# A change to a kernel

A Trainium2 kernel in raw Bass. Each change is traced through the code before it is run; then its result is given, and at the end why.

## The inputs

From the reference program:

~~~python
D_MODEL = 1024
BATCH = 1
SEQ = 256
DEPTH = 1
CHUNK = 64
EPS = 1e-6
D_CONV = D_MODEL
CONV_K = 31
SSM_EXPAND = 2
D_INNER = SSM_EXPAND * D_MODEL
SSM_HEADDIM = 64
SSM_HEADS = D_INNER // SSM_HEADDIM
SSM_GROUPS = 4
SSM_HPG = SSM_HEADS // SSM_GROUPS
SSM_STATE = 128
SSM_CONV_K = 4
N_BRANCHES = 2
IN_GLU = 2 * D_CONV
IN_Z = D_INNER
IN_XBC = D_INNER + 2 * SSM_GROUPS * SSM_STATE
IN_DT = SSM_HEADS
IN_GATE = N_BRANCHES * D_MODEL
D_IN_PROJ = IN_GLU + IN_Z + IN_XBC + IN_DT + IN_GATE
MOE_GROUPS = 8
MOE_EXPERTS_PER_GROUP = 8
N_EXPERTS = MOE_GROUPS * MOE_EXPERTS_PER_GROUP
MOE_TOP_K = 2
D_FF_EXPERT = D_MODEL // 2
MOE_BLOCK = 128
DEPTH_2 = 2
MLA_HEADS = 8
MLA_NOPE = 64
MLA_ROPE = 32
MLA_QK = MLA_NOPE + MLA_ROPE
MLA_V = 64
MLA_Q_RANK = 384
MLA_KV_RANK = 256
ROPE_BASE = 10000.0
Q_BLOCK = 128
GLA_HEADS = 4
GLA_DK = 64
GLA_DV = 128
GLA_GATE_RANK = 16
GLA_TAU = 16.0
GLA_CHUNK = 64
S5_CH = 512
S5_GROUP = 16
S5_GROUPS = S5_CH // S5_GROUP
S5_STATE = 64
def setup_inputs(seed=0):
    out = dict(first_inputs(seed))
    for name, value in second_inputs(seed + 1).items():
        if name != "x":
            out[name + "_2"] = value
    return out
def setup_inputs(seed=0):
    import zlib
    import numpy as np
    out = dict(_drawn_inputs(seed))
    spreads = {}
    factors = {'norm1_g': 7.474,
     'cv_dw_b': 8.0,
     'cv_ln_g': 8.0,
     'cv_ln_b': 8.0,
     'ssm_conv_b': 8.0,
     'd_skip': 99.575,
     'ssm_norm_g': 8.0,
     'b_grp': 8.0,
     'b_er': 7.026,
     'norm1_g_2': 2.864,
     'mla_q_norm_g_2': 8.0,
     'mla_kv_norm_g_2': 8.0,
     'mla_q_head_g_2': 8.0,
     'mla_k_head_g_2': 8.0,
     'gla_b_gate_2': 2.951,
     'gla_out_g_2': 5.898,
     's5_lam_re_2': 64.0,
     's5_lam_im_2': 16.573,
     's5_b_re_2': 31.744,
     's5_b_im_2': 31.768,
     's5_c_re_2': 32.36,
     's5_c_im_2': 32.544,
     's5_log_dt_2': 21.202,
     's5_b_glu_2': 58.622,
     'gate_b_2': 8.0,
     'norm2_g_2': 4.143}
    for name, (base, spread) in spreads.items():
        noise = np.random.default_rng([zlib.crc32(name.encode()), seed]).standard_normal(out[name].shape)
        drawn = base * np.exp(spread * noise) if base else spread * noise
        out[name] = jnp.asarray(drawn.astype(out[name].dtype))
    for name, factor in factors.items():
        out[name] = (out[name] * factor).astype(out[name].dtype)
    return out
~~~

## The kernel

This version passes the check below. Parts that the changes do not touch are left out, as marked.

~~~python
from contextlib import ExitStack
import numpy as np
import concourse.bass as bass
from concourse import mybir
F32 = mybir.dt.float32
I32 = mybir.dt.int32
U32 = mybir.dt.uint32
F32R = mybir.dt.float32r
ALU = mybir.AluOpType
ACT = mybir.ActivationFunctionType
AX = mybir.AxisListType
D = 1024
T = 256
NK = D // 128
NSLOT = 6
# ... lines 16 to 33 left out
CONST = [("ident", 128), ("ones", 128), ("amask", 128), ("lmask", 128), ("before", 128), ("iota", 256), ("upto", 64),
         ("kthr", 8), ("shift", 1), ("m64", 64), ("first", 2), ("id32", 32), ("cos", 32), ("sin", 32)]
ROWS = [("brt", 72), ("qhg0", 96), ("khg0", 96), ("qhg1", 96), ("khg1", 96)]
def offsets(table):
    at, out = 0, {}
    for name, width in table:
        out[name] = (at, width)
        at += width
    return out, at
AFTER = {
# ... lines 44 to 50 stand in the diff
    "gqk": ("mod", 12), "h_mid": ("mu", 1), "h_out": ("n1_scaled", 8), "head_sum": ("pads", 2), "hid_low": ("rest", 1), "hid_sq": ("taps", 8), "hid_sum": ("cs_parts", 1),
    "inner": ("ut", 8), "ket": ("uc_low", 8), "latent": ("uc_unit", 8), "mg": ("weighed", 32), "mg_low": ("xdt", 8), "n_low": ("y", 16),
    "n_mid": ("yc", 8), "neg_max": ("yc_low", 8), "oa": ("yz", 16), "ob": ("z_low", 8), "oc": ("zn", 16), "nl": ("eps", 2), "w_low": ("eps", 10), "outer": ("eps", 24),
}
class Line:
    def __init__(self, e, sem):
        self.e, self.sem, self.count, self.last = e, sem, {}, None
    def after(self, *results):
        for r in results:
# ... lines 60 to 64 left out
    def done(self, ins, sem=None):
# ... lines 66 to 85 left out
class Kernel:
    def __init__(self, nc, ctx, a, out):
        self.nc, self.ctx, self.a, self.out = nc, ctx, a, out
        self.sems = {}
        self.pb = [ctx.enter_context(nc.psum_tensor(f"pb{i}", [128, 512], F32)) for i in range(8)]
# ... lines 91 to 94 left out
        self.par_t, self.const_t, self.rows_t = self.sb("par", [128, pn]), self.sb("const", [128, cn]), self.sb("rows", [128, rn])
        self.par = lambda name: self.par_t[:, po[name][0]:po[name][0] + po[name][1]]
# ... lines 97 to 102 left out
        with ExitStack() as first:
            self.ring = first.enter_context(nc.sbuf_tensor("ring", [128, NSLOT, 4096], F32))
            self.ar = first.enter_context(nc.sbuf_tensor("ar", [128, 93, 256], F32))
# ... lines 106 to 112 left out
        self.held, self.bank = {}, {}
    def sb(self, name, shape, dt=F32):
        return self.ctx.enter_context(self.nc.sbuf_tensor(name, shape, dt))
    def s(self, name):
        name = AFTER[name][0] if name in AFTER else name
        if name not in self.sems:
            self.sems[name] = self.ctx.enter_context(self.nc.semaphore(f"s_{name}"))
        return self.sems[name]
    def at(self, name, n):
        return self.s(name), AFTER[name][1] + n if name in AFTER else n
    def tiles(self, at, n):
        return self.ar[:, at:at + n, :]
    def flat(self, at, n):
        return self.ar[:, :, :].rearrange("p a b -> p (a b)")[:, at * 256:at * 256 + n]
    def scratch(self, at, n):
        return self.ring[:, :, :].rearrange("p s n -> p (s n)")[:, 4 * 4096 + at * 256:4 * 4096 + at * 256 + n]
    def slot(self, i, shape):
        n = 1
        for d in shape[1:]:
            n *= d
        dst = self.ring[0:shape[0], i, 0:n]
        return dst.rearrange("p (k n) -> p k n", k=shape[1]) if len(shape) == 3 else dst
    def turn(self, e, out, x, n=128):
        return e.transpose(out, x, self.con("ident")[0:n, 0:n])
    def group(self, e, out, pairs):
        for i, (l, r) in enumerate(pairs):
# ... lines 139 to 150 left out
def token_sum(k, e, g, r, first, last):
    e.wait_ge(*k.at("square", g + 1))
    if first:
        e.wait_ge(*k.at("root", r))
    for tt in range(2):
        ins = e.matmul(k.pb[SUMS][:, tt:tt + 1], k.tiles(85 + g % 2, 1)[:, 0, 128 * tt:128 * tt + 128], k.con("ones")[:, 0:1],
                       start=(first and tt == 0), stop=(last and tt == 1))
    ins.then_inc(k.s("squared_sum"), 1)
def square_sum(k, e, g, r, first, last):
    e.wait_ge(*k.at("square", g + 1))
    if first and r:
        e.wait_ge(*k.at("root", r))
    e.matmul(k.pb[SUMS][:, 0:T], k.con("ones"), k.tiles(85 + g % 2, 1)[:, 0, :], start=first, stop=last).then_inc(k.s("squared_sum"), 1)
# ... lines 164 to 168 left out
def inverse_square(k, o, l):
    o.e.wait_ge(*k.at("squared_sum", SQ[f"mid{l}"] + 8))
    inv = k.tiles(88, 1)[:, 0, :]
    o.done(o.after().tensor_scalar(inv, k.pb[SUMS][:, 0:T], 1.0 / D, k.eps, ALU.mult, ALU.add), k.s("mid_mean"))
    o.done(o.after().reciprocal(inv, inv), k.s("mid_inverse"))
# ... lines 174 to 203 left out
AFTER.update({f"layer_slot{i}": (f"slot{i}", 16 * len(LOADS[i::4])) for i in range(4)})
# ... lines 205 to 212 left out
def mixer_slot(k, e, what, i, shape):
    n = LOADS.index((what, i))
    e.wait_ge(*k.at(f"slot{n % 4}", 16 * (n // 4 + 1)))
    return k.slot(n % 4, shape)
def mixer_sp(k, e):
    a, w_in = k.a, k.a["w_in"]
    e.dma_start(k.par_t[:, :], a["par"]).then_inc(k.s("par"), 16)
    e.dma_start(k.h[:, :, :], a["xT"].rearrange("(k p) n -> p k n", p=128)).then_inc(k.s("x"), 16)
    e.dma_start(k.const_t[:, :], a["const"]).then_inc(k.s("const"), 16)
    for n, (what, i) in enumerate(LOADS):
# ... lines 223 to 227 left out
        e.dma_start(k.slot(n % 4, [128, 8, wide]), w_tile(w, 0, 8, c0, c0 + wide)).then_inc(k.s(f"slot{n % 4}"), 16)
    for n, (what, i) in enumerate(TAIL_LOADS):
        if n < 2:
            e.wait_ge(*mixer_used(k, *last_in_slot(n)))
        else:
            e.wait_ge(*k.at("low", 2 * n - 2))
        src = {"cv": lambda: w_tile(a["w_cv_out"], 0, 8, 512 * i, 512 * i + 512),
               "ssm": lambda: w_tile(a["w_ssm_out"], 0, 16, 256 * i, 256 * i + 256),
               "mix": lambda: w_tile(a["w_mix_out"], 0, 8, 512 * i, 512 * i + 512)}[what]()
        e.dma_start(k.slot(n % 2, [128, 16, 256] if what == "ssm" else [128, 8, 512]), src).then_inc(k.s(f"raw{n % 2}"), 16)
    e.wait_ge(*k.at("mm_tail", 8))
    e.dma_start(k.flat(33, 576).rearrange("p (k n) -> p k n", n=72), a["w_rt"].rearrange("(k p) n -> p k n", p=128)).then_inc(k.s("w_rt"), 16)
class Mix:
    def __init__(self, k):
        self.n1, self.uc, self.xa, self.z, self.g = k.tiles(0, 8), k.tiles(8, 8), k.tiles(16, 24), k.tiles(40, 16), k.tiles(56, 16)
        self.ut = k.flat(72, 8 * 286).rearrange("p (b n) -> p b n", b=8)
        self.xt = k.flat(81, 3 * 259).rearrange("p (b n) -> p b n", b=3)
# ... lines 245 to 260 left out
def both_halves(k, low, high):
    first, second = (low, high) if low < high else (high, low)
    return k.act[:, first:second + 1:second - first, :]
def wide_product(k, e, b, wl, wh, both, xh, first, last):
    p = k.pb[b][:, :].rearrange("p (a n) -> p a n", a=2)
    if not last:
        e.matmul(p, wh, both, start=first, stop=False)
# ... lines 268 to 270 left out
def split_parts(k, j):
    i = LOADS.index(SPLIT[j]) % 4
    low, high = (k.raw[:, i, :] if i < 2 else k.parts[:, i - 2, :]), k.parts[:, 2 + j % 2, :]
    return k.slot(i, [128, 8, 512]), low.rearrange("p (k n) -> p k n", k=8), high.rearrange("p (k n) -> p k n", k=8)
def split_high(k, o, j, half):
    raw, low, high = split_parts(k, j)
    n = LOADS.index(SPLIT[j])
    o.e.wait_ge(*k.at(f"slot{n % 4}", 16 * (n // 4 + 1)))
# ... lines 279 to 282 left out
    o.done(o.e.activation(high[:, 4 * half:4 * half + 4, :], raw[:, 4 * half:4 * half + 4, :], ACT.Copy), k.s("w_high"))
def split_low(k, o, j, half):
    raw, low, high = split_parts(k, j)
    o.e.wait_ge(*k.at("w_high", 2 * j + half + 1))
    s = slice(4 * half, 4 * half + 4)
    o.done(o.e.tensor_tensor(low[:, s, :], raw[:, s, :], high[:, s, :].bitcast(F32), ALU.subtract), k.s("w_low"))
def halves(k, j, shape):
    n = shape[0] * shape[1]
    return [k.parts[:, 2 - 2 * (j % 2) + i, 0:n].rearrange("p (k n) -> p k n", k=shape[0]) for i in range(2)]
# ... lines 292 to 300 left out
def ada_columns(k, e, ring, blk):
    b = ring.take(("mod", blk))
    e.wait_ge(*k.at("ada_row", blk + 1))
    for i in range(2):
        ins = e.matmul(k.pb[b][:, i:4:2], k.scratch(17, 256)[:, 128 * i:128 * i + 128], k.con("first"), start=True, stop=True)
    ins.then_inc(k.s("ada_columns"), 1)
    ring.until(b, *k.at("mod", blk + 1))
def mixer_pe(k, e, emptied):
    m_ = Mix(k)
    n1, uc, xa, z = m_.n1, m_.uc, m_.xa, m_.z
    ring = Ring(e, [0, 1, 2, 3, 4, 5, 6], k.bank, emptied)
    e.wait_ge(*k.at("const", 16))
# ... lines 313 to 322 left out
    def projection(what, blk, i):
# ... lines 324 to 330 left out
        if (what, blk) not in SPLIT:
            return product(name, mixer_slot(k, e, what, blk, [128, 8, 512]) if i == 0 else k.slot(LOADS.index((what, blk)) % 4, [128, 8, 512]), 128 * i)
# ... lines 333 to 335 left out
        c = slice(128 * i, 128 * i + 128)
        for kt in range(8):
# ... lines 338 to 359 left out
    b, ins = product(("dt", 0), mixer_slot(k, e, "dt", 0, [128, 8, 128]), 0)
# ... lines 361 to 363 left out
    def filler():
# ... lines 365 to 370 left out
        else:
            w = k.slot(LOADS.index(("f", n // 4)) % 4, [128, 8, 512])
        b, ins = product(("f", n), w, 128 * (n % 4))
# ... lines 374 to 379 left out
    for i, x in enumerate((m_.dt[0:32, 0:128], m_.dt[0:32, 128:256], m_.cs[0:32, 0:128], m_.cs[0:32, 128:256], m_.rest)):
        ins = k.turn(e, k.pb[b][:, 32 * i:32 * i + 32], x, 32)
# ... lines 382 to 417 left out
    def group_sum(m):
# ... lines 419 to 421 left out
    for p in range(PAIRS + 1):
# ... lines 423 to 432 left out
        if p >= 2:
            group_sum(p - 2)
# ... lines 435 to 439 left out
    group_sum(PAIRS - 1)
# ... lines 441 to 447 left out
    def halved_product(n, w, c0, x, kt, late):
# ... lines 449 to 456 left out
        ins.then_inc(k.s("mm_tail"), 1)
# ... lines 458 to 462 left out
    for j in range(8):
        e.wait_ge(*k.at("low", 2 * j + 2))
# ... lines 465 to 486 left out
    b = ring.take(("const", 0))
    e.matmul(k.pb[b][:, 0:72], k.con("ones"), moe.const, start=True, stop=True).then_inc(k.s("mm_rt"), 1)
# ... lines 489 to 494 left out
def mixer_ac(k, e, o):
    m_ = Mix(k)
    n1, uc, xa, z, g = m_.n1, m_.uc, m_.xa, m_.z, m_.g
    e.wait_ge(*k.at("par", 16))
    e.wait_ge(*k.at("eps", 2))
    o.done(o.after().activation(k.sc, k.par("c"), ACT.Silu), k.s("silu_c"))
# ... lines 501 to 518 left out
        for half in range(2):
# ... lines 520 to 529 left out
    for half in range(2):
        split_high(k, o, 3, half)
    sw = k.par("sw").rearrange("p (m j) -> p m j", j=4)
    for m in range(24):
# ... lines 534 to 542 left out
        o.done(e.activation(xa[:, m, :], acc, ACT.Identity, scale=sw[:, m, 3:4], bias=k.par("sb")[:, m:m + 1]), k.s("xt"))
# ... lines 544 to 548 left out
    o.done(o.after().activation(m_.ex, m_.ex, ACT.Exp, scale=-1.0))
    o.done(o.after().activation(m_.ea, k.par("alog"), ACT.Exp))
    o.done(o.after().activation(m_.ex, m_.ex, ACT.Ln, bias=1.0), k.s("ln1p"))
# ... lines 552 to 617 left out
    for m in range(8):
        e.wait_ge(*k.at("uc_unit", m + 1))
        o.done(e.activation(uc[:, m, :], uc[:, m, :], ACT.Silu, scale=k.par("lng")[:, m:m + 1], bias=k.par("lnb")[:, m:m + 1]))
# ... lines 621 to 637 left out
def tail_high(k, o, j):
    shape = tail_shape(j)
    slot, landed = tail_raw(j)
    raw, (low, high) = k.slot(slot, [128] + shape), halves(k, j, shape)
    o.e.wait_ge(*k.at(f"raw{slot}", landed))
    if j >= 2:
        o.e.wait_ge(*k.at("mm_tail", TAIL_GROUPS[j - 2]))
# ... lines 645 to 650 left out
    s = shape[0] // 2
    for i in range(2):
        o.done(o.e.activation(high[:, s * i:s * i + s, :], raw[:, s * i:s * i + s, :], ACT.Copy), k.s("high"))
def tail_low(k, o, j):
    shape = tail_shape(j)
    raw, (low, high) = k.slot(tail_raw(j)[0], [128] + shape), halves(k, j, shape)
    s = shape[0] // 2
    for i in range(2):
        o.e.wait_ge(*k.at("high", 2 * j + i + 1))
        o.done(o.e.tensor_tensor(low[:, s * i:s * i + s, :], raw[:, s * i:s * i + s, :], high[:, s * i:s * i + s, :].bitcast(F32), ALU.subtract), k.s("low"))
def mixer_ve(k, e, o):
# ... lines 662 to 669 left out
    def ada_add(blk):
        e.wait_ge(*k.at("ada_columns", blk + 1))
        c0 = 4 * blk
        o.done(o.after().tensor_tensor(k.mod[:, c0:c0 + 4], k.pb[k.bank["mod", blk]][:, 0:4], k.par("bada")[:, c0:c0 + 4], ALU.add), k.s("mod"))
    e.wait_ge(*k.at("par", 16))
    for blk in range(4):
        ada_add(blk)
    o.done(o.after().scalar_tensor_tensor(m_.g1, k.mod[:, 8:16], 1.0, k.par("n1g"), ALU.add, ALU.mult))
# ... lines 678 to 685 left out
        for half in range(2):
            split_low(k, o, j, half)
    cw = k.par("cw").rearrange("p (m j) -> p m j", j=31)
    taps, ready, made = [0], [0], {}
    def run_taps(n):
        for _ in range(min(n, ready[0] - taps[0])):
            pair, t = divmod(taps[0], 62)
# ... lines 693 to 695 left out
            if j == 0:
                made[m] = o.done(e.tensor_scalar(uc[:, m, :], ut[:, m, 0:T], cw[:, m, 0:1], k.par("cb")[:, m:m + 1], ALU.mult, ALU.add))
# ... lines 698 to 715 left out
    sw = k.par("sw").rearrange("p (m j) -> p m j", j=4)
# ... lines 717 to 734 left out
    o.done(o.after().tensor_scalar(dt, k.pb[k.bank["dt", 0]][:, 0:T], k.par("dtb"), None, ALU.add), k.s("dt"))
# ... lines 736 to 738 left out
    for i in range(2):
        s = slice(128 * i, 128 * i + 128)
# ... lines 741 to 766 left out
    def gather(m):
        e.wait_ge(*k.at("mixed", 2 * m + 2))
        t = o.done(e.scalar_tensor_tensor(xa[:, m, :], xa[:, m, :], k.par("dsk")[:, m:m + 1], k.pb[k.bank["y", m]][:, 0:T], ALU.mult, ALU.add), k.s("y"))
# ... lines 770 to 772 left out
    def norm(grp):
# ... lines 774 to 777 left out
        for i in range(4):
            m = 4 * grp + i
            o.done(e.scalar_tensor_tensor(z[:, m, :], z[:, m, :], k.par("sng")[:, m:m + 1], inv, ALU.mult, ALU.mult), k.s("zn"))
# ... lines 781 to 823 left out
    for j in range(8):
        if j == 6:
            yc_low(7)
            o.done(e.scalar_tensor_tensor(g2, k.mod[:, 32:40], 1.0, k.par("n2g"), ALU.add, ALU.mult))
        if j == 7:
            e.wait_ge(*k.at("w_rt", 16))
            t = o.done(e.tensor_scalar(moe.const, moe.wr[:, 0, :], k.mod[:, 24:25], None, ALU.mult))
            for i in range(1, 8):
                t = o.done(o.after(t).scalar_tensor_tensor(moe.const, moe.wr[:, i, :], k.mod[:, 24 + i:25 + i], moe.const, ALU.mult, ALU.add),
# ... lines 833 to 835 left out
        for n in range(TAIL_GROUPS[j - 1] if j else 0, TAIL_GROUPS[j]):
            acc = k.pb[k.bank["tail", n]][:, 0:T]
            e.wait_ge(*k.at("mm_tail", n + 1))
# ... lines 839 to 849 left out
def mixer_po(k, e):
    e.wait_ge(*k.at("mod", 4))
    e.dma_start(k.rows_t[:, :], k.a["rows"].partition_broadcast(128).squeeze(1)).then_inc(k.s("rows"), 16)
    e.wait_ge(*k.at("mod", 8))
    e.wait_ge(*k.at("rows", 16))
    e.dma_start(k.shift.rearrange("(m q) -> q m", q=128), k.mod[:, 24:32], allow_slow_non_contiguous=True).then_inc(k.s("rows"), 16)
    e.wait_ge(*k.at("rows", 32))
    e.dma_start(k.misc[:, 208:216], k.shift.rearrange("(p k) -> p k", k=8)).then_inc(k.s("rows"), 16)
class Moe:
    def __init__(self, k):
        self.nt = k.flat(8, 2048).rearrange("p (t n) -> p t n", t=2)
        self.wr = k.flat(33, 576).rearrange("p (k n) -> p k n", n=72)
        self.at, self.f = 0, k.flat(38, 1280)
# ... lines 863 to 866 left out
        self.neg, self.ssum, self.gif, self.eif, self.eif2, self.dv, self.ex = (self.new(2) for _ in range(7))
# ... lines 868 to 870 left out
        self.asg = pair(64)
        self.cnt, self.nb, self.bend, self.bs = (self.new(1)[0:64, :] for _ in range(4))
        self.over, self.cmp, self.dg = self.new(8)[0:64, :], self.new(NMORE)[0:64, :], self.new(64)[0:64, :]
        self.pos, self.far, self.base, self.first = (pair(2) for _ in range(4))
        self.hg = k.tiles(24, 8)
        self.const, self.brt = self.ppr[:, 0, :, :].rearrange("p j n -> p (j n)")[:, 0:72], self.oh[:, 0, :, :].rearrange("p j n -> p (j n)")[:, 0:72]
        self.rl = k.flat(20, 256)
        self.inv, self.shift = k.tiles(88, 1)[:, 0, 0:2], k.misc[:, 208:216]
        self.xg = [k.tiles(4 * i, 4).rearrange("p a b -> p (a b)").rearrange("p (k n) -> p k n", n=128) for i in range(2)]
        self.hs = [k.flat(16 + 2 * i, 512) for i in range(2)]
        self.ht = [k.flat(20 + 2 * i, 512).rearrange("p (f n) -> p f n", f=4) for i in range(2)]
        self.yb = [k.flat(24 + 4 * i, 1024) for i in range(2)]
        self.sel = [k.flat(32 + i, 256).rearrange("p (t n) -> p t n", t=2) for i in range(2)]
        self.sw = [k.flat(34 + i, 256).rearrange("p (t n) -> p t n", t=2) for i in range(2)]
        self.swt = [k.flat(36 + i, 256) for i in range(2)]
        self.eq = k.flat(85, 512).rearrange("p (t j n) -> p t j n", t=2, j=2)
    def new(self, n):
        self.at += n
        return self.f[:, self.at - n:self.at]
# ... lines 890 to 906 stand in the diff
    for q in range(QUADS):
        if q == QUADS - 1:
            e.wait_ge(*k.at("table", 2))
            count = e.value_load(k.tab[0:1, NMORE:NMORE + 1], min_val=0, max_val=NMORE)
        quad(q)
    in_sections(k, e, quad, count, QUADS)
def in_sections(k, e, quad, count, q):
    with e.If(count > 4 * q - NEAR):
        quad(q)
        e.wait_ge(*k.at("combined", q))
        if q + 1 < NBLK // 4:
# ... lines 918 to 927 stand in the diff
            held["count"] = e.value_load(k.tab[0:1, NMORE:NMORE + 1], min_val=0, max_val=NMORE)
        if q >= NEAR // 4:
# ... lines 930 to 952 stand in the diff
    emptied[SUMS] = k.at("root", ROOT["h"] + 1)
    ring = Ring(e, [0, 1, 2, SUMS], k.bank, emptied)
    ones = k.con("ones")
    lg = ring.take(("lg", 0))
    e.wait_ge(*k.at("logits", 1))
    for tt in range(2):
        ins = k.turn(e, k.pb[lg][:, 72 * tt:72 * tt + 72], v.rl[0:72, 128 * tt:128 * tt + 128], 72)
    ins.then_inc(k.s("logits_turned"), 1)
    ring.until(lg, *k.at("lg", 3))
    for tt in range(2):
        for half in range(2):
# ... lines 964 to 968 left out
    for tt in range(2):
        b = ring.take(("place", tt))
        e.wait_ge(*k.at("asg", tt + 1))
        pairs = [(k.con("before"), v.asg[:, tt, :])] + [(ones, v.asg[:, 0, :])] * tt
# ... lines 973 to 975 left out
    k.group(e, k.pb[more][0:64, 0:1], [(v.asg[:, i, :], ones[:, 0:1]) for i in range(2)]).then_inc(k.s("counted"), 1)
    def count_more(step):
        p = k.pb[more]
        e.wait_ge(*k.at("blocks", step))
        if step == 1:
            k.group(e, p[0:64, 2:3], [(k.con("upto")[0:64, :], v.nb)]).then_inc(k.s("counted"), 1)
        else:
            e.matmul(p[0:1, 4:4 + NMORE], ones[0:64, 0:1], v.cmp, start=True, stop=True)
# ... lines 984 to 992 stand in the diff
            for b in range(3, 7):
                e.wait_ge(*emptied.pop(b))
        e.wait_ge(*k.at("swt", q + 1))
        e.wait_ge(*k.at("y_low", q + 1))
        e.wait_ge(*k.at("y_high", q + 1))
        for m in range(8):
            ins = e.matmul(moe_sum(k, m), v.yb[i][:, 128 * m:128 * m + 128], v.swt[i], start=(q == 0 and m % 2 == 0), stop=(q == QUADS - 1 and m % 2 == 1))
        ins.then_inc(k.s("moe_summed" if q == QUADS - 1 else "combined"), 1)
    def quad(q):
# ... lines 1002 to 1005 left out
        for half in range(2):
            b = ring.take(("xg", 2 * q + half))
            for m in range(4):
                kt = 4 * half + m
                ins = k.group(e, k.pb[b][:, 128 * m:128 * m + 128], [(v.nt[:, tt, kt:1024:8], v.sel[i][:, tt, :]) for tt in range(2)])
            ins.then_inc(k.s("mm_xg"), 1)
            ring.until(b, *k.at("xg", 2 * q + half + 1))
        if q == 0:
            count_more(1)
        elif q < QUADS:
            combine(q - 1)
        e.wait_ge(*k.at("xg", 2 * q + 2))
# ... lines 1018 to 1028 stand in the diff
            ring.until(b, *k.at("gated" if r else "silu_h", q + 1))
            if r == 0:
                b = ring.take(("swt", q))
                e.wait_ge(*k.at("sw", q + 1))
                for tt in range(2):
                    ins = k.turn(e, k.pb[b][:, 128 * tt:128 * tt + 128], v.sw[i][:, tt, :])
                ins.then_inc(k.s("sw_turned"), 1)
                ring.until(b, *k.at("swt", q + 1))
        b = ring.take(("ht", q))
        e.wait_ge(*k.at("gated", q + 1))
        for m in range(4):
            ins = k.turn(e, k.pb[b][:, 128 * m:128 * m + 128], v.hs[i][:, m:512:4])
        ins.then_inc(k.s("h_turned"), 1)
        ring.until(b, *k.at("ht", q + 1))
# ... lines 1043 to 1054 stand in the diff
        ring.until(yb[1], *k.at("y_high", q + 1))
        if q >= QUADS:
            combine(q)
    kept = {}
    all_quads(k, e, lambda q: (kept.update(emptied) if q == QUADS else None, quad(q)))
    combine(QUADS - 1)
    emptied.update(kept)
    e.wait_ge(*emptied.pop(SUMS))
    for m in range(8):
# ... lines 1064 to 1071 left out
def moe_ac(k, e, o):
# ... lines 1073 to 1082 left out
    for tt in range(2):
        e.wait_ge(*k.at("neg", tt + 1))
        o.done(o.after().activation(v.junk[:, tt, :], v.lg[:, tt, 0:8], ACT.Exp, bias=v.neg[:, tt:tt + 1], accum_out=v.ssum[:, tt:tt + 1]), k.s("group_sum"))
        e.wait_ge(*k.at("dv", tt + 1))
        o.done(o.after().activation(v.ex[:, tt:tt + 1], v.dv[:, tt:tt + 1], ACT.Exp), k.s("ex"))
    def quad(q):
# ... lines 1089 to 1091 left out
        e.wait_ge(*k.at("mm_13", 4 * q + 2))
# ... lines 1093 to 1099 left out
        e.wait_ge(*k.at("mm_2", 2 * q + 2))
        o.done(o.after().activation(v.yb[i][:, 0:512], k.pb[k.bank["yb", 2 * q]][:, :], ACT.Copy), k.s("y_low"))
    all_quads(k, e, lambda q: (o.after() if q == QUADS else None, quad(q)))
# ... lines 1103 to 1114 left out
def moe_ve(k, e, o):
    v = Moe(k)
    iota, lg = k.con("iota"), v.lg
    e.wait_ge(*k.at("rows", 16))
    e.wait_ge(*k.at("mm_rt", 1))
    o.done(o.after().tensor_tensor(v.brt, k.pb[k.bank["const", 0]][:, 0:72], k.row("brt"), ALU.add), k.s("lg"))
    o.done(e.tensor_tensor(k.misc[:, 20:28], k.par("fg"), k.par("n1g0"), ALU.mult))
    o.done(e.tensor_tensor(squared_gain(k), k.par("fg"), k.par("fg"), ALU.mult))
# ... lines 1123 to 1125 left out
    one = [slice(tt, tt + 1) for tt in both]
# ... lines 1127 to 1135 left out
    for tt in both:
        o.done(e.tensor_scalar(v.neg[:, one[tt]], v.gm[:, tt, 0:1], -1.0, None, ALU.mult), k.s("neg"))
# ... lines 1138 to 1151 left out
    for tt in both:
        o.done(o.after(t[tt]).tensor_tensor(v.asg[:, tt, :], v.oh[:, tt, 0, :], v.oh[:, tt, 1, :], ALU.add), k.s("asg"))
    for tt in both:
        o.done(e.tensor_tensor(v.dv[:, one[tt]], v.em2[:, tt, 0:1], v.em[:, tt, 0:1], ALU.subtract), k.s("dv"))
# ... lines 1156 to 1163 left out
    t = [o.done(o.after(t[tt], u[tt]).tensor_tensor(v.first[:, tt, :], v.pos[:, tt, :], v.base[:, tt, :], ALU.add)) for tt in both]
    for tt in both:
        o.done(o.after(t[tt]).scalar_tensor_tensor(v.first[:, tt, :], v.far[:, tt, :], 65536.0, v.first[:, tt, :], ALU.mult, ALU.add))
    def weights():
        e.wait_ge(*k.at("group_sum", 2))
# ... lines 1169 to 1173 left out
    def count_more(step):
# ... lines 1175 to 1186 left out
        else:
# ... lines 1188 to 1190 left out
            for tt in both:
# ... lines 1192 to 1194 left out
                o.done(o.after().tensor_scalar(v.far[:, tt, :], v.first[:, tt, :], float(BLKROWS * NEAR), None, ALU.is_lt))
# ... lines 1196 to 1198 left out
    def quad(q):
# ... lines 1200 to 1204 left out
        place = v.first if q < NEAR // 4 else v.dst
# ... lines 1206 to 1209 left out
        if q == 0:
            count_more(0)
            e.wait_ge(*k.at("rows", 48))
        for half in range(2):
            e.wait_ge(*k.at("mm_xg", 2 * q + half + 1))
            if q >= 2:
                e.wait_ge(*k.at("mm_13", 4 * (q - 1)))
            d = v.xg[i][:, 4 * half:4 * half + 4, :]
            shift = v.shift[:, 4 * half:4 * half + 4].unsqueeze(2).to_broadcast([128, 4, 128])
            o.done(o.after().tensor_tensor(d, k.pb[k.bank["xg", 2 * q + half]][:, :].rearrange("p (k n) -> p k n", n=128), shift, ALU.add), k.s("xg"))
# ... lines 1220 to 1231 left out
        e.wait_ge(*k.at("mm_13", 4 * q + 4))
        o.done(o.after().tensor_tensor(v.hs[i], v.hs[i], k.pb[k.bank["h", 2 * q + 1]][:, :], ALU.mult), k.s("gated"))
        e.wait_ge(*k.at("h_turned", q + 1))
        if q >= 2:
            e.wait_ge(*k.at("mm_2", 2 * (q - 1)))
        o.done(o.after().tensor_copy(v.ht[i].rearrange("p f n -> p (f n)"), k.pb[k.bank["ht", q]][:, :]), k.s("ht"))
        e.wait_ge(*k.at("mm_2", 2 * q + 2))
        if q >= 2:
            e.wait_ge(*k.at("combined", q - 1))
        o.done(o.after().tensor_copy(v.yb[i][:, 512:1024], k.pb[k.bank["yb", 2 * q + 1]][:, :]), k.s("y_high"))
    all_quads(k, e, lambda q: (o.after() if q == QUADS else None, quad(q)))
# ... lines 1243 to 1258 left out
def moe_square(k, m):
    return k.flat(16 + m % 4, 256)
# ... lines 1261 to 1270 left out
AT = {u[0]: i for i, u in enumerate(UNITS)}
NUNIT = len(UNITS)
def emptied(name, l):
    i = AT[name]
    on = UNITS[i][4]
    n = sum(u[4] == on for u in UNITS)
    return f"unit_{on}", l * n + sum(u[4] == on for u in UNITS[:i + 1])
# ... lines 1278 to 1304 left out
def weave(units, main, space, first_branch, settled=False, leading=False):
    units.upto("kpe1")
    for step, tiles in enumerate(TILES):
# ... lines 1308 to 1320 left out
def first_branch_of(step):
    at = sum(FIRST_BRANCH[:step])
    return range(at, at + FIRST_BRANCH[step]) if step >= 0 else range(0)
class Layer:
    def __init__(self, k, l):
# ... lines 1326 to 1329 left out
        self.gv = k.flat(37, 1024).rearrange("p (t n) -> p t n", t=2)
# ... lines 1331 to 1334 left out
        self.kt = k.scratch(8, 2048).rearrange("p (h n) -> p h n", h=8)
# ... lines 1336 to 1338 left out
        self.v = k.flat(65, 1024).rearrange("p (t h n) -> p t h n", t=2, h=8)
# ... lines 1340 to 1347 left out
        self.at = k.scratch(17, 512).rearrange("p (b n) -> p b n", b=2)
        self.gsq = k.scratch(20, 1024).rearrange("p (h n) -> p h n", h=4)
        self.groot, self.ginv = k.scratch(24, 256), k.scratch(0, 256)
        self.bt = [k.flat(57 + 2 * i, 512).rearrange("p (t n) -> p t n", t=4) for i in range(2)]
        self.ct = [k.flat(61 + 2 * i, 512).rearrange("p (s n) -> p s n", s=16) for i in range(2)]
        buf = [k.flat(69 + 2 * i, 512).rearrange("p (q n) -> p q n", q=2) for i in range(8)]
# ... lines 1354 to 1356 left out
        f = k.flat(83, 512)
        names = ("lr", "st", "a", "b", "kr", "r", "th", "dn", "e", "s1", "sh", "re", "im", "m2", "cr", "ci", "u", "w")
        self.p = {n: f[:, 16 * i:16 * i + 16] for i, n in enumerate(names)}
# ... lines 1360 to 1362 left out
        self.high = [k.act[:, 24 + m, :] for m in range(32)]
        self.low = [k.act[:, (56 + m if m < 24 else m - 24), :] for m in range(32)]
# ... lines 1365 to 1375 left out
def ff_source(a, l, j):
# ... lines 1377 to 1380 left out
    half, kb = divmod(j - 10, 4)
    return w_tile(a["w_ff2_2"][l], 8 * kb, 8 * kb + 8, 512 * half, 512 * half + 512)
class Slots:
# ... lines 1384 to 1386 left out
    def load(self, e, name, i, shape, src, used):
# ... lines 1388 to 1390 left out
        e.dma_start(self.k.slot(i, shape), src).then_inc(self.k.s(f"layer_slot{i}"), 16)
        self.k.held[self.l, name] = (i, self.count[i])
        self.free[i] = used
def unit_done(l, i):
    return "mm_unit", l * NUNIT + i + 1
def layer_sp(k, e, l, slots):
    a = k.a
    slots.l = l
    if l:
        slots.free = [("ff_low", 2 * NSPLIT * l - 2), ("ff_low", 2 * NSPLIT * l)] + 2 * [("mm_ff", 72 * l)]
    def columns(name, i):
        at = AT[name]
# ... lines 1403 to 1425 left out
    slots.load(e, "raw", 3, [128, 8, 512], ff_source(a, l, 0), ("ff_low", 2 * (NSPLIT * l + 1)))
# ... lines 1427 to 1429 left out
    for j in range(1, NSPLIT):
        if j < 3:
            e.wait_ge(*k.at(*slots.free[j % 2]))
        else:
            e.wait_ge(*k.at("ff_low", 2 * (NSPLIT * l + j - 1)))
        e.dma_start(k.slot(j % 2, [128, 8, 512]), ff_source(a, l, j)).then_inc(k.s(f"ff_raw{j % 2}"), 16)
def layer_pe(k, e, l, emptied_by):
    v = Layer(k, l)
    n = v.n
    ring, s5_ring, mla_ring = (Ring(e, banks, k.bank, emptied_by) for banks in ([0, 1], [2, 3], [5, 6, 7]))
    def landed(name, shape):
        i, count = k.held[l, name]
        e.wait_ge(*k.at(f"layer_slot{i}", count))
        return k.slot(i, shape)
    def unit_parts():
        for i, (name, cols, at, wide, on) in enumerate(UNITS):
            if cols:
                w = landed(name, [128, 8, cols[1] - cols[0]])
# ... lines 1448 to 1464 left out
            elif name[:-1] in ("kpe", "gv"):
                ts = slice(128 * int(name[-1]), 128 * int(name[-1]) + 128)
# ... lines 1467 to 1474 left out
    def project(tt, hb, what):
        ts, at = slice(128 * tt, 128 * tt + 128), 4 * l + 2 * tt + hb
        b = mla_ring.take((what, at))
        if what == "q":
            w = landed("wq", [128, 3, 768])
            k.group(e, k.pb[b][:, 0:384], [(v.cq[:, j, ts], w[:, j, 384 * hb:384 * hb + 384]) for j in range(3)]).then_inc(k.s("mm_q"), 1)
            mla_ring.until(b, *k.at("qm", at + 1))
        else:
            w = landed("wk", [128, 2, 1024])
# ... lines 1484 to 1494 left out
    def scores(step):
        tt, hb = divmod(step, 2)
        nk, ts = 128 * (tt + 1), slice(128 * tt, 128 * tt + 128)
# ... lines 1498 to 1508 left out
        for kt in range(step // 2 + 1):
# ... lines 1510 to 1515 left out
    def attend(step):
        tt, hb = divmod(step, 2)
# ... lines 1518 to 1524 left out
    def main(phase, i):
# ... lines 1526 to 1547 left out
        elif phase == "exp" and i == 0:
            w = landed("lr_gate", [16, 256])
# ... lines 1550 to 1557 left out
        elif phase == "intra":
# ... lines 1559 to 1561 left out
            for h in range(4):
                n, hp = h // 2, 64 * (h % 2)
                for c in range(4):
                    sp, col, s = 64 * (c % 2), 64 * (2 * n + c // 2), slice(64 * c, 64 * c + 64)
# ... lines 1566 to 1630 left out
    def inputs(u):
# ... lines 1632 to 1638 left out
        for q in range(2):
            s5_ring.until(both[q], *k.at("demodulated", 16 * l + 2 * u + q + 1))
        ins.then_inc(k.s("mm_in"), 1)
    def outputs(u):
# ... lines 1643 to 1645 left out
        for j, (z, i) in enumerate(((v.pr, 0), (v.pi, 0), (v.sx, 1), (v.sy, 1))):
# ... lines 1647 to 1650 left out
    def space(step, u):
# ... lines 1652 to 1658 left out
        elif step == "last" and u == 2:
            w = landed("glu", [128, 4, 512])
# ... lines 1661 to 1665 left out
    def branch(br, m, ring):
        name, x = BRANCHES[br][0], (v.oa, v.ob, v.oc)[br]
        w, at = landed(name, [128, 4, 1024]), 24 * l + 8 * br + m
# ... lines 1669 to 1678 left out
    ring = wide
# ... lines 1680 to 1684 left out
    def halved_product(b, j, i, x, first, last, late=None, late_from=0):
        wl, wh = halves(k, j, [8, 512])
        c0 = 128 * i
        for kt in range(8):
# ... lines 1689 to 1691 left out
            e.matmul(k.pb[b][:, 0:T], wh[:, kt, c0:c0 + 128], xh, start=(first and kt == 0), stop=False)
            e.matmul(k.pb[b][:, 0:T], wl[:, kt, c0:c0 + 128], xh, start=False, stop=False)
            ins = e.matmul(k.pb[b][:, 0:T], wh[:, kt, c0:c0 + 128], xl, start=False, stop=(last and kt == 7))
        ins.then_inc(k.s("mm_ff"), 1)
    mid = SQ[f"mid{l}"]
    for j in range(10):
        e.wait_ge(*k.at("ff_low", 2 * (NSPLIT * l + j + 1)))
        for i in range(4):
# ... lines 1700 to 1706 left out
            else:
# ... lines 1708 to 1712 left out
                ins.then_inc(k.s("mm_ff"), 1)
# ... lines 1714 to 1717 left out
    for half in range(2):
        bs = [wide.take(("ff2", 8 * l + 4 * half + i)) for i in range(4)]
        for kb in range(4):
            j = 10 + 4 * half + kb
            e.wait_ge(*k.at("ff_low", 2 * (NSPLIT * l + j + 1)))
            e.wait_ge(*k.at("hid_low", 32 * l + 8 * kb + 8))
            wl, wh = halves(k, j, [8, 512])
            for i in range(4):
                for kt in range(8):
                    m = 8 * kb + kt
                    ins = wide_product(k, e, bs[i], wl[:, kt, 128 * i:128 * i + 128], wh[:, kt, 128 * i:128 * i + 128], v.both[m], v.high[m],
                                       kb == 0 and kt == 0, kb == 3 and kt == 7)
                ins.then_inc(k.s("mm_ff"), 1)
# ... lines 1731 to 1744 left out
def ff_raw(k, e, l, j):
    if j == 0:
        i, count = k.held[l, "raw"]
        e.wait_ge(*k.at(f"layer_slot{i}", count))
        return k.slot(i, [128, 8, 512])
    e.wait_ge(*k.at(f"ff_raw{j % 2}", 16 * (9 * l + (j + 1) // 2 if j % 2 else 8 * l + j // 2)))
    return k.slot(j % 2, [128, 8, 512])
def ff_high(k, o, l, j):
    raw, (low, high) = ff_raw(k, o.e, l, j), halves(k, j, [8, 512])
    if j >= 2:
        o.e.wait_ge(*k.at("mm_ff", 72 * l + FF_GROUPS[j - 2]))
    elif j == 1:
        o.e.wait_ge(*k.at("ff_low", 2 * (NSPLIT * l + 1)))
# ... lines 1758 to 1762 left out
    for i in range(2):
        o.done(o.e.activation(high[:, 4 * i:4 * i + 4, :], raw[:, 4 * i:4 * i + 4, :], ACT.Copy), k.s("ff_high"))
def ff_low(k, o, l, j):
    raw, (low, high) = ff_raw(k, o.e, l, j), halves(k, j, [8, 512])
    for i in range(2):
        o.e.wait_ge(*k.at("ff_high", 2 * (NSPLIT * l + j) + i + 1))
        o.done(o.e.tensor_tensor(low[:, 4 * i:4 * i + 4, :], raw[:, 4 * i:4 * i + 4, :], high[:, 4 * i:4 * i + 4, :].bitcast(F32), ALU.subtract), k.s("ff_low"))
def space_steps_ac(k, e, o, l, part):
    p = Layer(k, l).p
    if part == 0:
        o.done(o.after().activation(p["st"], k.par(f"ldt{l}"), ACT.Exp), k.s("s5_step"))
# ... lines 1774 to 1778 left out
def space_steps_ve(k, e, o, l, part):
    p, li = Layer(k, l).p, k.par(f"lim{l}")
    def tt_(to, x, y, op, sem=None):
        o.done(o.after().tensor_tensor(to, x, y, op), sem)
    def ts_(to, x, s1, s2, op0, op1, sem=None):
        o.done(o.after().tensor_scalar(to, x, s1, s2, op0, op1), sem)
    def stt_(to, x, s1, y, op0, op1, sem=None):
        o.done(o.after().scalar_tensor_tensor(to, x, s1, y, op0, op1), sem)
    if part == 0:
        ts_(p["lr"], k.par(f"lre{l}"), -1e-4, None, ALU.min, ALU.bypass)
# ... lines 1789 to 1793 left out
    elif part == 1:
# ... lines 1795 to 1798 left out
    elif part == 2:
# ... lines 1800 to 1806 left out
    elif part == 3:
# ... lines 1808 to 1814 left out
    elif part == 4:
# ... lines 1816 to 1823 left out
def layer_ac(k, e, o, l):
# ... lines 1825 to 1828 left out
    def unit_parts():
        for i, (name, cols, at, wide, on) in enumerate(UNITS):
            if on == "ac":
                e.wait_ge(*k.at("mm_unit", NUNIT * l + i + 1))
                acc = k.pb[k.bank["unit", l, i]][:, 0:T]
                if name.startswith("gate"):
# ... lines 1835 to 1837 left out
                    o.done(e.activation(v.gate[:, m % 16, :], acc, ACT.Sigmoid, bias=k.par(f"gateb{l}")[:, m:m + 1]), k.s("unit_ac"))
# ... lines 1839 to 1858 left out
        elif phase in ("rope_k", "keep_k"):
# ... lines 1860 to 1903 left out
        o.done(o.after(t).activation(s, s, ACT.Sin, scale=6.283185))
# ... lines 1905 to 1933 left out
    for j in range(NSPLIT):
# ... lines 1935 to 1942 left out
        for i in range(4):
# ... lines 1944 to 1949 left out
            elif j < 10:
                m -= 8
                e.wait_ge(*k.at("mm_ff", 72 * l + 8 + m + 1))
# ... lines 1953 to 1958 left out
            elif j in (13, 17):
                m = 4 * (j // 17) + i
                e.wait_ge(*k.at("mm_ff", 72 * l + (56 if j == 13 else 72) - 3 + i))
# ... lines 1962 to 1978 left out
def layer_ve(k, e, o, l):
# ... lines 1980 to 1988 left out
        for i, (name, cols, at, wide, on) in enumerate(UNITS):
# ... lines 1990 to 2178 left out
            t = o.done(e.tensor_tensor(v.sy[:, q, :], vr, s[:, q, :], ALU.mult), k.s("demodulated"))
# ... lines 2180 to 2225 left out
        at = 24 * l + 8 * br + m
# ... lines 2227 to 2258 left out
    for j in range(NSPLIT):
# ... lines 2260 to 2271 left out
        for i in range(4):
            m = 4 * j + i
            if j < 2:
                e.wait_ge(*k.at("mm_ff", 72 * l + m + 1))
# ... lines 2276 to 2291 left out
            elif j in (13, 17):
                m = 4 * (j // 17) + i
                e.wait_ge(*k.at("out_half", 8 * l + m + 1))
# ... lines 2295 to 2303 left out
def layer_po(k, e, l):
    v = Layer(k, l)
    e.wait_ge(*(k.at("mm_ff", 72) if l else k.at("moe_summed", 1)))
    e.memset(k.flat(57, 2048), 0.0).then_inc(k.s("s5_zero"), 1)
    e.wait_ge(*k.at("s5_zero", l + 1))
    for i, part in enumerate(("re", "im")):
        sb, sc = k.a[f"s5b_{part}{l}"], k.a[f"s5c_{part}{l}"]
        for par in range(2):
            for q in range(4):
                p0 = 32 * q + 16 * par
                e.dma_start(v.bt[i][p0:p0 + 16, :, 64 * par:64 * par + 64], sb.rearrange("(t q) i p -> q i t p", q=8)[2 * q + par]).then_inc(k.s("s5_bc"), 16)
            e.dma_start(v.ct[i][64 * par:64 * par + 64, :, 16 * par:16 * par + 16], sc.rearrange("(s g) p i -> g p s i", g=2)[par]).then_inc(k.s("s5_bc"), 16)
# ... lines 2316 to 2320 left out
def build(nc, a, out):
    with ExitStack() as ctx:
        k = Kernel(nc, ctx, a, out)
        with nc.Block() as block:
            @block.sync
            def _(e):
# ... lines 2327 to 2329 left out
                e.wait_ge(*k.at("mm_2", 2 * QUADS))
# ... lines 2331 to 2361 left out
def lay_out(i):
# ... lines 2363 to 2369 left out
    rows = {"brt": np.concatenate([ij["b_grp"], ij["b_er"]])}
# ... lines 2371 to 2378 left out
        for part in ("re", "im"):
# ... lines 2380 to 2382 left out
    for name, (at, width) in offsets(PAR)[0].items():
        table[:cols[name].shape[0], at:at + width] = cols[name]
    line = np.zeros((1, sum(w for _, w in ROWS)), np.float32)
    for name, (at, width) in offsets(ROWS)[0].items():
# ... lines 2387 to 2423 left out
~~~

## The check

Each version is built for the chip and then run in the instruction-level simulator with its race detector on. The run must end, and the outputs must be finite and agree with the reference within bounds. A version can fail by a data race, a semaphore race, a deadlock, NaN or inf, wrong values, a read of memory that it has not written, or a refusal by the build. The simulator fills memory that was never written with NaN and refuses most reads of bytes that still belong to an earlier tile.

## Change 1, to the kernel above

~~~diff
--- before.py
+++ after.py
@@ -44,7 +44,7 @@
     "mm_branch": ("ada_columns", 12), "mm_gate": ("ada_rows", 12), "mm_glu": ("cb", 4), "mm_in": ("cs_row", 16), "mm_inner": ("dt_turned", 1),
     "mm_intra": ("mean_sum", 1), "mm_ket": ("mixed", 32), "mm_kv": ("mm_a", 8), "mm_o": ("mm_b", 8), "mm_out": ("mm_dt", 1), "mm_outer": ("mm_f", 32),
     "mm_pt": ("mm_x", 24), "mm_spread": ("mm_rt", 2), "ginv": ("tail", 24), "mm_q": ("x_turned", 8),
-    "mid_mean": ("neg", 2), "mid_inverse": ("dv", 2), "out_half": ("group_sum", 2), "demodulated": ("asg", 2), "expert12": ("par", 16), "expert13": ("x", 16), "expert14": ("const", 16), "ff_high": ("high", 16), "ff_low": ("low", 16), "mm_ff": ("mm_tail", 24),
+    "mid_mean": ("neg", 2), "mid_inverse": ("dv", 2), "out_half": ("group_sum", 2), "demodulated": ("asg", 2), "ff_high": ("high", 16), "ff_low": ("low", 16), "mm_ff": ("mm_tail", 24),
     "angle": ("ada_row", 12), "eb": ("exp", 32), "exped": ("ln1p", 1), "gate_ln": ("n1", 8), "nh": ("silu_c", 1), "w_high": ("silu_c", 9), "gelu": ("silu_c", 23), "glu": ("sg", 8),
     "groot": ("uc_high", 8), "gsq": ("xa", 24), "head_root": ("xt", 24), "mg_high": ("yc_high", 8), "n_high": ("z_high", 8), "hid_high": ("zg", 32),
     "at": ("centred", 8), "bc": ("col", 1), "branch": ("conv", 24), "fraction": ("dt", 1), "gate_in": ("gt", 4),
@@ -890,17 +890,20 @@
 QUADS = NEXP // 4
 GAINED = 2
 PLACES = 128
-EARLY = 9
-HALVES = 2 * NSLOT + 5
-def half_slot(k, n, shape):
-    n %= HALVES
-    if 4 <= n < EARLY:
-        home = k.flat(43 + 8 * (n - 4), 2048)
+MATRICES = 8
+def matrix_home(k, n, kt):
+    n %= MATRICES
+    if 2 <= n < 4:
+        home = k.flat(43 + 16 * (n - 2), 4096)
     else:
-        first, slot = (0, 0) if n < 4 else (EARLY, 4) if n < EARLY + 4 else (EARLY + 4, 2)
-        i, half = divmod(n - first, 2)
-        home = k.ring[:, slot + i, 2048 * half:2048 * half + 2048]
-    return home.rearrange("p (k n) -> p k n", k=shape[1])
+        home = k.ring[:, (0, 1, None, None, 4, 5, 2, 3)[n], :]
+    return home.rearrange("p (k n) -> p k n", k=kt)
+def in_halves(q, r):
+    return q == QUADS - 1 and r == 2
+def matrix_landed(n, half):
+    if half and in_halves(n // 12, n % 12 // 4):
+        return f"expert_end{n % 4}", 16
+    return f"expert{n % MATRICES}", 16 * (n // MATRICES + 1)
 def in_pair(q):
     return q % 2 if q < QUADS else 0
 def all_quads(k, e, quad):
@@ -918,10 +921,10 @@
             in_sections(k, e, quad, count, q + 1)
 def moe_sp(k, e):
     a = k.a
+    held = {}
     def used(n):
-        q, r, half = n // 24, n % 24 // 8, n % 8 // 4
-        return k.at("mm_13", 4 * q + 2 * r + half + 1) if r < 2 else k.at("mm_2", 2 * q + half + 1)
-    held = {}
+        q, r = n // 12, n % 12 // 4
+        return k.at("mm_13", 4 * q + 2 * r + 2) if r < 2 else k.at("mm_2", 2 * q + 2)
     def quad(q):
         if q == NEAR // 4:
             e.wait_ge(*k.at("table", 2))
@@ -930,23 +933,25 @@
             xs = [e.value_load(k.tab[0:1, 4 * q - NEAR + j:4 * q - NEAR + j + 1], min_val=0, max_val=NEXP - 1) for j in range(4)]
             filled = [held["count"] > 4 * q - NEAR + j for j in range(4)]
         for r, name in enumerate(("w1", "w3", "w2")):
-            kt = 4 if r < 2 else 2
-            for half in range(2):
+            kt = 8 if r < 2 else 4
+            rows = [slice(0, kt // 2), slice(kt // 2, kt)] if in_halves(q, r) else [slice(0, kt)]
+            for half, part in enumerate(rows):
                 for j in range(4):
-                    n = 24 * q + 8 * r + 4 * half + j
-                    if n >= HALVES:
-                        e.wait_ge(*used(n - HALVES))
+                    n = 12 * q + 4 * r + j
+                    if n >= MATRICES:
+                        e.wait_ge(*used(n - MATRICES))
                     elif n == 0:
                         e.wait_ge(*k.at("low", 16))
-                    elif n in (EARLY, EARLY + 4):
-                        e.wait_ge(*k.at("mm_tail", 20 if n == EARLY else 24))
+                    elif n in (4, 6):
+                        e.wait_ge(*k.at("mm_tail", 20 if n == 4 else 24))
                     w = a[name][4 * q + j:4 * q + j + 1] if q < NEAR // 4 else a[name][bass.ds(xs[j], 1)]
-                    src = w.rearrange("a (p k) n -> p (a k) n", p=128)[:, kt * half:kt * half + kt, :]
-                    home = half_slot(k, n, [128, kt, 2048 // kt])
+                    src = w.rearrange("a (p k) n -> p (a k) n", p=128)[:, part, :]
+                    home = matrix_home(k, n, kt)[:, part, :]
+                    landed = k.s(matrix_landed(n, half)[0])
                     if q < NEAR // 4:
-                        e.dma_start(home, src).then_inc(k.s(f"expert{n % HALVES}"), 16)
+                        e.dma_start(home, src).then_inc(landed, 16)
                     else:
-                        e.dma_start(home, src, cond=filled[j]).then_inc(k.s(f"expert{n % HALVES}"), 16)
+                        e.dma_start(home, src, cond=filled[j]).then_inc(landed, 16)
     all_quads(k, e, quad)
 def moe_pe(k, e, emptied):
     v = Moe(k)
@@ -984,9 +989,9 @@
             e.matmul(p[0:1, 4 + NMORE:5 + NMORE], v.nb, ones[0:64, 0:1], start=True, stop=True)
             e.matmul(p[:, PLACES:PLACES + 64], ones[0:64, :], v.dg, start=True, stop=True).then_inc(k.s("counted"), 1)
             ring.until(more, *k.at("dst", 2))
-    def slot(n, shape):
-        e.wait_ge(*k.at(f"expert{n % HALVES}", 16 * (n // HALVES + 1)))
-        return half_slot(k, n, shape)
+    def matrix(n, half, kt):
+        e.wait_ge(*k.at(*matrix_landed(n, half)))
+        return matrix_home(k, n, kt)
     def combine(q):
         i = in_pair(q)
         if q == 0:
@@ -1018,11 +1023,11 @@
         for r in range(2):
             b = ring.take(("h", 2 * q + r))
             for half in range(2):
-                w = [slot(24 * q + 8 * r + 4 * half + j, [128, 4, 512]) for j in range(4)]
+                w = [matrix(12 * q + 4 * r + j, half, 8) for j in range(4)]
                 for m in range(4):
                     kt = 4 * half + m
                     for j in range(4):
-                        ins = e.matmul(k.pb[b][32 * j:32 * j + 32, :], v.xg[i][:, kt, 32 * j:32 * j + 32], w[j][:, m, :], start=(kt == 0), stop=(kt == 7))
+                        ins = e.matmul(k.pb[b][32 * j:32 * j + 32, :], v.xg[i][:, kt, 32 * j:32 * j + 32], w[j][:, kt, :], start=(kt == 0), stop=(kt == 7))
                 ins.then_inc(k.s("mm_13"), 1)
             if q == 0 and r == 0:
                 count_more(2)
@@ -1043,12 +1048,12 @@
         e.wait_ge(*k.at("ht", q + 1))
         yb = [ring.take(("yb", 2 * q + c)) for c in range(2)]
         for half in range(2):
-            w = [slot(24 * q + 16 + 4 * half + j, [128, 2, 1024]) for j in range(4)]
+            w = [matrix(12 * q + 8 + j, half, 4) for j in range(4)]
             for m in range(2):
                 kt = 2 * half + m
                 for c in range(2):
                     for j in range(4):
-                        ins = e.matmul(k.pb[yb[c]][32 * j:32 * j + 32, :], v.ht[i][:, kt, 32 * j:32 * j + 32], w[j][:, m, 512 * c:512 * c + 512],
+                        ins = e.matmul(k.pb[yb[c]][32 * j:32 * j + 32, :], v.ht[i][:, kt, 32 * j:32 * j + 32], w[j][:, kt, 512 * c:512 * c + 512],
                                        start=(kt == 0), stop=(kt == 3))
             ins.then_inc(k.s("mm_2"), 1)
         ring.until(yb[0], *k.at("y_low", q + 1))
~~~

### Trace

1. The diff, in order.
 - `AFTER` drops the aliases `expert12`, `expert13` and `expert14` onto `par`, `x` and `const`.
 - `half_slot` with 17 half-matrix homes becomes `matrix_home` with 8 whole homes: ring slots 0, 1, 4, 5, 2, 3 and `flat(43, 4096)`, `flat(59, 4096)`.
 - `matrix_landed` names the semaphore, with `expert_end0..3` for the second half of the last static quad's w2.
 - `moe_sp` moves `held`, rewrites `used`, numbers loads `12*q + 4*r + j`, and moves the `mm_tail` waits to n = 4 and 6.
 - `moe_pe` replaces `slot` by `matrix` and indexes weights by `kt` rather than `m`.

2. Semaphore names. `at` adds an offset only for names in `AFTER`. The printed table has no entry for `expert0..7` or `expert_end0..3`, so all twelve are fresh and start at 0. Before, seventeen names existed with three aliased, which made fourteen own semaphores. The total falls by two, so the limit of 256 that the Trainium skill's overview page gives is no nearer. Is `par` still right without its alias? Its only printed increment is the 16 in `mixer_sp`, and its waits are for 16. The same holds for `x` and `const` as far as printed.

3. Homes and bounds. Index n%8 = 2 gives tiles 43 to 58, and 3 gives tiles 59 to 74, since 4096/256 = 16. The old five halves covered tiles 43 to 82, so the new area is a subset. `Moe.f` is `flat(38, 1280)`, tiles 38 to 42, and `eq` starts at 85; neither meets 43 to 74. The ring homes take a whole 4096-element slot each. The eight homes are disjoint.

4. Shapes. For w1 and w3, kt = 8: the source is 1024 rows by 512, rearranged to [128, 8, 512], and the home is [128, 8, 512]. For w2, kt = 4: the source is 512 rows by 1024, giving [128, 4, 1024], and so is the home. In the last static quad the rows are slices 0:2 and 2:4, two disjoint pieces. The DMA is fp32 to fp32 with 128 partitions outermost and contiguous 16 KiB rows, well short of descriptor limits.

5. Matmul indices. Old half 1, m = 2 read local row 2 of a home loaded from k = 4..7, i.e. k = 6. The new read is `w[j][:, kt, :]` with kt = 4*1+2 = 6. For w2, half 1, m = 1: kt = 3, and column slice `512 * c:512 * c + 512` fits 1024. PSUM targets, start and stop flags are unchanged.

6. First loads against the mixer tail. n = 0 waits `low` 16; n = 1, 2, 3 follow on the same sequencer, so they are issued after that wait. They write slots 0 and 1 and tiles 43 to 74. The old n = 0..8 wrote slots 0, 1 and tiles 43 to 82 after exactly that wait. Is any byte now written earlier in dependency terms? Slots 4 and 5 come at n = 4, 5 behind `mm_tail` 20, as old 9..12 did; slots 2 and 3 at n = 6, 7 behind `mm_tail` 24, as old 13..16 did. Every byte keeps its guard. `mm_tail` needs only tail loads already issued, so the waits do not close a cycle.

7. Reuse, by hand. `used(n)` must mean both halves of n were consumed. PE increments `mm_13` after each half: quad q, r, half ends at 4q+2r+half+1, so both halves are at 4q+2r+2, as printed; `mm_2` both halves at 2q+2.
 - n = 8..11 (w2, q0) reuse w1 q0: `mm_13` 2.
 - n = 12..15 (w1, q1) reuse w3 q0: `mm_13` 4.
 - n = 16..19 (w3, q1) reuse w2 q0: `mm_2` 2.
 - n = 20..23 (w2, q1) reuse w1 q1: `mm_13` 6.
 PE attaches these increments to matmuls, and the tensor engine page states that matmuls complete in program order, so the last one covers the four columns of tiles.

8. Could these waits deadlock? n = 16 wants `mm_2` 2, which PE reaches at the end of quad 0 and which needs n = 8..11, already issued after `mm_13` 2. PE in quad 1 wants n = 12..15 before its w3, and those need only `mm_13` 4. `combine(0)` sits in quad 1 and needs no quad 1 weights. `mm_13` 6 needs only w1 of quad 1. Each need points backward in PE's order. The pattern has period two quads and repeats. At `q == NEAR // 4` SP waits `table` 2 before loading; the producing lines are partly left out, but that wait still falls at the same quad, and all loads of earlier quads are still ahead of it.

9. Landed counts. Each n increments `expert{n%8}` by 16 once, so after n the count is 16*(n//8+1). Can n+8 raise it before n is fully landed, which the DMA page warns about for two transfers sharing a semaphore? n+8 waits `used(n)`, which follows PE's wait on n. Only one transfer per semaphore is in flight.

10. Last static quad, q = QUADS-1, r = 2. SP sends half 0 of four matrices on `expert{n%8}`, then half 1 on `expert_end{n%4}`; n%4 = j since 12q+8 is a multiple of 4. Each end semaphore gets 16 once. PE half 0 waits `expert`, reads rows 0 and 1; half 1 calls `matrix_landed(n, 1)` and waits `expert_end` 16, then reads rows 2 and 3. Do both halves wait for the home to be free? Both pass `used(n - 8)`, w1 of the same quad. For other r, half 1 repeats the `expert` wait, harmless.

11. Conditional sections, q >= QUADS. `in_halves` is false there, so each load is whole. n continues from 12*QUADS: the first four reuse w3 of quad QUADS-1, the next four reuse its w2 with `mm_2` 2*QUADS, which covers both halves and so both semaphores. Sections nest, so a section never runs with an earlier one skipped, and the counts stay exact. `e.wait_ge(*k.at("combined", q))` holds SP until that section's products are done.

12. Skipped transfers, `cond=filled[j]`. Could a home be unwritten? Quad 0 has twelve loads over eight homes, and static near quads load without a condition, so every home holds finite weights before any conditional one. How the skipped transfer increments is left to the builder, and the form of the call is unchanged.

13. After the experts. The printed wait `mm_2` 2*QUADS in the sync block covers all static homes whatever their layout. The Pool memset of tiles 57 to 64 in `layer_po` waits `moe_summed` 1, after the last products on the tile 43..74 homes. The hidden lines 2331 to 2361 are not seen; no printed line still uses `HALVES`, `EARLY` or `half_slot`.

14. Weighing. Nothing found fails. The riskiest new access is PE's read of rows 2 and 3 of w2 in the last static quad, closed by `return f"expert_end{n % 4}", 16`; next is the reuse of a home after eight loads, closed by the `used(n - MATRICES)` wait. The forecast is a pass, with a small remainder for the omitted lines.

Verdict before the run: it passes the check (chance of passing: 93 in 100).

### Result

The version passed the check. It also gave the right result on a Trainium2 chip.

## Why change 1 passed

A near version failed with a semaphore race:

~~~text
SemaphoreRace: PE (I-7881) waits for semaphore $122 s_expert4 >= 384, which can be met by SP (I-1699) (incremented it to 384) and also by SP (I-1717) (incremented it to 400): on hardware the wait may pass after either.
~~~

From that version to this one:

~~~diff
--- before.py
+++ after.py
@@ -902,8 +902,7 @@
     return q == QUADS - 1 and r == 2
 def matrix_landed(n, half):
-    q, r = n // 12, n % 12 // 4
-    halved = in_halves(q, r)
-    before = sum(in_halves(m // 12, m % 12 // 4) for m in range(n % MATRICES, n, MATRICES))
-    return 16 * (n // MATRICES + 1 + before + (half if halved else 0))
+    if half and in_halves(n // 12, n % 12 // 4):
+        return f"expert_end{n % 4}", 16
+    return f"expert{n % MATRICES}", 16 * (n // MATRICES + 1)
 def in_pair(q):
     return q % 2 if q < QUADS else 0
@@ -937,5 +936,5 @@
             kt = 8 if r < 2 else 4
             rows = [slice(0, kt // 2), slice(kt // 2, kt)] if in_halves(q, r) else [slice(0, kt)]
-            for part in rows:
+            for half, part in enumerate(rows):
                 for j in range(4):
                     n = 12 * q + 4 * r + j
@@ -949,8 +948,9 @@
                     src = w.rearrange("a (p k) n -> p (a k) n", p=128)[:, part, :]
                     home = matrix_home(k, n, kt)[:, part, :]
+                    landed = k.s(matrix_landed(n, half)[0])
                     if q < NEAR // 4:
-                        e.dma_start(home, src).then_inc(k.s(f"expert{n % MATRICES}"), 16)
+                        e.dma_start(home, src).then_inc(landed, 16)
                     else:
-                        e.dma_start(home, src, cond=filled[j]).then_inc(k.s(f"expert{n % MATRICES}"), 16)
+                        e.dma_start(home, src, cond=filled[j]).then_inc(landed, 16)
     all_quads(k, e, quad)
 def moe_pe(k, e, emptied):
@@ -991,5 +991,5 @@
             ring.until(more, *k.at("dst", 2))
     def matrix(n, half, kt):
-        e.wait_ge(*k.at(f"expert{n % MATRICES}", matrix_landed(n, half)))
+        e.wait_ge(*k.at(*matrix_landed(n, half)))
         return matrix_home(k, n, kt)
     def combine(q):
~~~

The riskiest place is the w2 load of the quad chosen by `q == QUADS - 1 and r == 2`, the only load split in two. Both pieces of a matrix pass the same reuse wait, `used(n - MATRICES)`, and SP waits for neither piece before issuing the other, so both are in flight together.

The near version counted both on `expert{n % MATRICES}`. Its message fits this: 384 = 16 * 24, so n // 8 = 23, and n % 8 = 4 gives n = 188 = 12 * 15 + 8, matrix j = 0 of w2 in quad 15. PE's wait for the first piece (384) could also be met after the increment to 400, which belongs to the second piece.

The DMA page gives the hazard: each engine posts its own +1, so one transfer's early completions can fill another's count, and PE may read rows that have not landed.

Here `return f"expert_end{n % 4}", 16` puts the second piece on its own semaphore, and `landed = k.s(matrix_landed(n, half)[0])` makes SP increment that one. Later loads on `expert{n % MATRICES}` wait through `used` for PE to have consumed the earlier matrix, so each semaphore has one transfer in flight.

The trace in hindsight. The forecast was right. Step 10 decided it, by pairing each piece with its own semaphore, with step 9's finding of one transfer in flight per semaphore.

Step 4 is false in "contiguous 16 KiB rows" for the split w2: each piece takes 2 of 4 rows of 1024 fp32, which is 8 KiB per partition; 16 KiB holds for whole matrices only. Nothing depended on it.

Step 12 left a skipped transfer's increment to the builder, and steps 8 and 13 rested in part on left-out lines (who increments `table`, what follows in the sync block). The pass settles these for the tested input; sections or skips that input did not take are not run.

To carry over. When loads are regrouped and one of them stays split, check for each piece that every increment of its semaphore that the consumer's wait does not count is ordered after that wait or after the increments it counts: for example by a separate semaphore per piece, or a wait by the issuer between them.
